# A change to a kernel

A Trainium2 kernel in raw Bass. Each change is traced through the code before it is run; then its result is given, and at the end why.

## The inputs

From the reference program:

~~~python
D_MODEL = 1024
BATCH = 1
SEQ = 1024
DEPTH = 2
DEC_BATCH = 8
DEC_SEQ = 1
PAST_LEN = 4096
PAGE_SIZE = 128
N_EVEN = (DEPTH + 1) // 2
N_ODD = DEPTH // 2
N_MEM = 256
NORM_EPS = 1e-6
RW_HD = 64
RW_W = D_MODEL // 2
RW_HEADS = RW_W // RW_HD
LORA_W = 64
LORA_A = 64
LORA_G = 128
RW_COLS = 3 * RW_W + LORA_W + LORA_A + LORA_G
RW_SPLITS = [RW_W, 2 * RW_W, 3 * RW_W, 3 * RW_W + LORA_W, 3 * RW_W + LORA_W + LORA_A]
RW_LN_EPS = RW_HD * 1e-5
LRU_W = D_MODEL // 2
LRU_BLOCKS = 8
LRU_BD = LRU_W // LRU_BLOCKS
CONV_W = 4
LRU_C = 8.0
AB_COLS = RW_COLS + 2 * LRU_W
MIX_W = RW_W + LRU_W
SB_HD = 64
SB_W = D_MODEL
SB_HEADS = SB_W // SB_HD
Q_BLOCK = 128
SB_BIAS_LO = -8.0
SB_BIAS_HI = -5.0
MEM_HEADS = 4
MEM_W = D_MODEL // 2
MEM_HD = MEM_W // MEM_HEADS
D_FF = -(-8 * D_MODEL // (3 * 256)) * 256
kernel_name = "rwkv7_rglru_stickbreak_hybrid_step"
~~~

The reference program's inputs, by name, type and shape:

~~~text
x_prompt: float32 [1, 1024, 1024]
x_sample: float32 [8, 1, 1024]
state_rwkv_wkv: float32 [1, 8, 8, 64, 64]
state_rwkv_shift: float32 [1, 8, 1792]
state_lru_h: float32 [1, 8, 512]
state_lru_conv: float32 [1, 8, 3, 512]
cache_sb_k: float32 [1, 320, 128, 16, 64]
cache_sb_v: float32 [1, 320, 128, 16, 64]
page_table: int32 [8, 32]
cache_mem_k: float32 [2, 8, 256, 4, 128]
cache_mem_v: float32 [2, 8, 256, 4, 128]
mem_prompt: float32 [1, 256, 1024]
g_mix: float32 [2, 1024]
g_mem: float32 [2, 1024]
g_memkv: float32 [2, 1024]
g_ffn: float32 [2, 1024]
wq_mem: float32 [2, 1024, 512]
wk_mem: float32 [2, 1024, 512]
wv_mem: float32 [2, 1024, 512]
wo_mem: float32 [2, 512, 1024]
qn_mem: float32 [2, 128]
kn_mem: float32 [2, 128]
w_ffn_gate: float32 [2, 1024, 2816]
w_ffn_up: float32 [2, 1024, 2816]
w_ffn_down: float32 [2, 2816, 1024]
w_in_ab: float32 [1, 1024, 2816]
mu_shift: float32 [1, 1792]
rw_w0: float32 [1, 512]
rw_w2: float32 [1, 64, 512]
rw_a0: float32 [1, 512]
rw_a2: float32 [1, 64, 512]
rw_g2: float32 [1, 128, 512]
rw_kk: float32 [1, 512]
rw_ka: float32 [1, 512]
rw_rk: float32 [1, 512]
rw_lnx_w: float32 [1, 512]
rw_lnx_b: float32 [1, 512]
lru_conv_w: float32 [1, 4, 512]
lru_conv_b: float32 [1, 512]
lru_wa: float32 [1, 8, 64, 64]
lru_ba: float32 [1, 512]
lru_wx: float32 [1, 8, 64, 64]
lru_bx: float32 [1, 512]
lru_lambda: float32 [1, 512]
w_out_ab: float32 [1, 1024, 1024]
w_qkv_sb: float32 [1, 1024, 3072]
w_out_sb: float32 [1, 1024, 1024]
sb_bias: float32 [1, 16]
~~~

## The kernel

This version passes the check below. Parts that the changes do not touch are left out, as marked.

~~~python
from contextlib import ExitStack, contextmanager
from collections import namedtuple
import numpy as np
import concourse.bass as bass
from concourse import mybir
F32 = mybir.dt.float32
F32R = mybir.dt.float32r
I32 = mybir.dt.int32
BF16 = mybir.dt.bfloat16
ALU = mybir.AluOpType
ACT = mybir.ActivationFunctionType
AX = mybir.AxisListType
ds = bass.DynSlice
P = 128
D = 1024
DT = D // P
T = 1024
TT = T // P
NS = 8
NT = T + NS
N4 = NT // 4
N3 = NT // 3
PAD = 4
RW = 512
RWT = RW // P
RW_COLS = 1792
RWC_T = RW_COLS // P
# ... lines 28 to 33 left out
HD = 64
C = 64
NC = T // C
MEM = 256
MH = 4
SBH = 16
PAGES = 32
# ... lines 41 to 75 left out
    def link(ins):
        count[0] += 1
        ins.then_inc(sem, 1)
        eng.wait_ge(sem, count[0])
# ... lines 80 to 109 left out
def load_inputs(nc, g, d, ps):
    NG = 2 * (TT + 1)
    with ExitStack() as mem:
# ... lines 113 to 115 left out
        with phase(nc, ("tok_in", TT + 1), "rows_in", "state_in", "turned", "taken_act", "taken_dve", "copied",
# ... lines 117 to 164 left out
            def _(pe):
                for n in range(NG):
# ... lines 167 to 172 left out
                    for k in range(4):
                        kk = 4 * half + k
# ... lines 175 to 204 left out
    return record(sq=squares, rms=stack.enter_context(tensor(nc, "rms", [32 * n, w])))
# ... lines 206 to 227 left out
        last = pe.matmul(ps[:, 3 + c, 0:w], g.ident[0:32 * n, 32 * c:32 * c + 1].to_broadcast([32 * n, P]), room.rms[:, :],
                         start=True, stop=True)
# ... lines 230 to 258 left out
def project(nc, g, ps, tiles, kt, x, takes, gains=None, split=None, reload=None, spill=None, squares=None, early=()):
# ... lines 260 to 347 left out
        act.activation(cols3(dst), banks, ACT.Copy, scale=scale).then_inc(s.taken, 1)
# ... lines 349 to 382 left out
def b_pages(g, b, p):
    at = b * PAGES + p
    return g.pages[0:1, at:at + 1]
def ffn(nc, g, d, ps, layer, N, score=None):
    nb, w = cut(N)
    slots = 6 // nb
    def out_of(q):
        at = (q % slots) * nb
# ... lines 391 to 403 left out
    with ExitStack() as mem:
# ... lines 405 to 418 left out
        with phase(nc, ("w_in", 2), "w_high", "w_low", "product", "gate_taken", "hid_raw", "hid_high", "hid_low", "added",
# ... lines 420 to 531 left out
            def _(pe):
                def spread(b):
                    if b:
                        pe.wait_ge(s.dve_prod, sum(not score_on_pool(x) for x in range(b * PAGES)))
                    else:
                        pe.wait_ge(s.short_in, 16)
                    for n in range(2):
                        last = pe.matmul(ps[:, 6 + n, :], g.ident[0:NS, b:b + 1].to_broadcast([NS, P]), qshort[:, n * 512:(n + 1) * 512],
                                         start=True, stop=True)
                    last.then_inc(s.spread_q, 1)
# ... lines 542 to 574 left out
def samples_ahead(nc, g, d, ps, score):
# ... lines 576 to 593 left out
    with ExitStack() as mem:
# ... lines 595 to 597 left out
        sq, rms = sb("s_squares", [P, DT, NS]), sb("s_rms", [P, NS])
# ... lines 599 to 610 left out
        with phase(nc, ("w_in", AHEAD), "used", "kept_act", "kept_dve", "turned", "made", "squared", "summed", "rooted",
# ... lines 612 to 636 left out
            def _(act):
# ... lines 638 to 644 left out
                for n in range(0, NG, 2):
# ... lines 646 to 652 left out
                    act.activation(part[:, 0, 0:w], ps[:, 0, 0:w], ACT.Copy).then_inc(s.kept_act, 1)
                for half in range(2):
                    act.wait_ge(s.turned, NG - 1 + half)
                    act.activation(qrow[:, half * 512:(half + 1) * 512], ps[0:NS, 6 + half, :], ACT.Copy, scale=HD ** -0.5).then_inc(s.copied, 1)
            @block.vector
            def _(dve):
                def norm(r, gains):
# ... lines 660 to 662 left out
                    dve.tensor_tensor(sq[:, :, :], X8, rms[:, :].unsqueeze(1).to_broadcast([P, DT, NS]), ALU.mult).then_inc(s.scaled, 1)
# ... lines 664 to 668 left out
                for n in range(1, NG, 2):
# ... lines 670 to 677 left out
                    if n + 1 == turned_after["down"]:
                        dve.wait_ge(s.turned, turned_after["down"])
                        dve.tensor_tensor(X8, ps[:, 4, 0:DT * NS].rearrange("p (k b) -> p k b", b=NS), X8, ALU.add).then_inc(s.added, 1)
                        norm(1, COL["g_mix"] + DT)
            @block.tensor
            def _(pe):
# ... lines 684 to 703 left out
                def turn(n):
# ... lines 705 to 708 left out
                    else:
                        bank = {"gate": 2, "up": 3, "down": 4}[kind]
# ... lines 711 to 727 left out
def layer0_mixer(nc, g, d, ps):
    with ExitStack() as mem:
        lru = mem.enter_context(tensor(nc, "lru_gate", [P, LRU_T, NT]))
        big = mem.enter_context(tensor(nc, "rwkv_rows", [P, RWC_T, PAD + NT]))
# ... lines 732 to 755 left out
def store_shift_rows(nc, g, d, ps, big, px):
    with ExitStack() as mem:
        rows = mem.enter_context(tensor(nc, "shift_rows", [16, 5, 512], F32))
        with phase(nc, "turned", "copied", "stored") as (s, block):
# ... lines 760 to 770 left out
            def _(act):
                act.wait_ge(s.turned, 1)
                act.activation(rows[0:9, 0:3, :], ps[0:9, 0:3, :], ACT.Copy).then_inc(s.copied, 1)
                act.activation(rows[0:9, 3, 0:256], ps[0:9, 3, 0:256], ACT.Copy).then_inc(s.copied, 1)
                act.activation(rows[0:11, 4, :], ps[0:11, 4, :], ACT.Copy).then_inc(s.copied, 1)
            @block.sync
            def _(sp):
                flat = rows[:, 0:4, :].rearrange("p a c -> p (a c)")
                sp.wait_ge(s.copied, 3)
# ... lines 780 to 784 left out
def rg_lru(nc, g, d, ps, px, gate, kept, masks):
    par, q = g.par, COL
    with ExitStack() as mem:
# ... lines 788 to 790 left out
        tmp = mem.enter_context(tensor(nc, "lru_tmp", [P, NT], F32))
# ... lines 792 to 794 left out
        with phase(nc, "cleared", "w_in", "padded", "steps", "lam_x", "gated", "lam_exp", "lam_sum", "lam_log", "conv", "gates_a", "gates_x", "gate_sig",
                   "log_a", "decayed", "tanhs", "under_root", "rooted", "gelus", "scanned", "turned", "rows", "stored", "pool_steps") as (s, block):
            @block.gpsimd
            def _(pool):
                pool.memset(wax[:, :, :, :], 0.0).then_inc(s.cleared, 1)
                pool.memset(px[:, :, 0:PAD], 0.0).then_inc(s.padded, 1)
# ... lines 801 to 846 left out
            def _(dve):
# ... lines 848 to 851 left out
                dve.tensor_scalar(lam[:, 1, :], lam[:, 0, :], 1.0, None, ALU.add).then_inc(s.lam_sum, 1)
# ... lines 853 to 863 left out
                for k in range(LRU_T):
# ... lines 865 to 871 left out
                    dve.sem_inc(s.conv, 1)
# ... lines 873 to 876 left out
                for k in range(LRU_T):
                    dve.wait_ge(s.tanhs, k + 1)
                    link(dve.tensor_tensor(tmp[:, :], xc[:, k, :], xc[:, k, :], ALU.mult))
                    dve.scalar_tensor_tensor(gr[:, k, :], tmp[:, :], 1.0, gr[:, k, :], ALU.add, ALU.mult).then_inc(s.under_root, 1)
                    dve.wait_ge(s.under_root, k + 1)
                dve.wait_ge(s.gated, LRU_T)
                for k in range(LRU_T):
# ... lines 884 to 887 left out
                    dve.tensor_tensor(gr[:, k, T:NT], gr[:, k, T:NT], gi[:, k, T:NT], ALU.add).then_inc(s.scanned, 1)
# ... lines 889 to 933 left out
def token_shift(nc, g, d, ps, big, w2a, g2):
    mu = COL["mu_shift"]
    with ExitStack() as mem:
# ... lines 937 to 939 left out
        with phase(nc, "w_in", "steps", "pool_diff", "shifted", "act_steps") as (s, block):
# ... lines 941 to 947 left out
            def _(dve):
# ... lines 949 to 955 left out
                for n, k in enumerate(SHIFT_ORDER):
# ... lines 957 to 964 left out
                    dve.scalar_tensor_tensor(row[:, PAD:PAD + T], change, g.par[:, mu + k:mu + k + 1],
                                             row[:, PAD:PAD + T], ALU.mult, ALU.add).then_inc(s.shifted, 1)
            @block.scalar
            def _(act):
                act.wait_ge(s.shifted, 2)
                act.wait_ge(s.steps, 4)
                act.activation(big[:, 13, PAD:PAD + NT], big[:, 13, PAD:PAD + NT], ACT.Sigmoid).then_inc(s.act_steps, 1)
                act.activation(big[0:64, 12, PAD:PAD + NT], big[0:64, 12, PAD:PAD + NT], ACT.Tanh).then_inc(s.act_steps, 1)
            @block.gpsimd
            def _(pool):
                pool.wait_ge(s.steps, 1)
                for j, n in enumerate(POOL_ROWS):
                    if j >= 2:
                        pool.wait_ge(s.shifted, POOL_ROWS[j - 2] + 1)
                    row = big[:, SHIFT_ORDER[n], :]
# ... lines 980 to 985 stand in the diff
        def sb(name, shape):
            return mem.enter_context(tensor(nc, name, shape, F32))
        names = ["r", "k", "v", "lw", "cum", "a", "kk", "bonus", "e_cum", "e_neg", "e_prev", "tmp"]
        buf = {n: sb(f"pair_{n}", [P, NT]) for n in names}
        rs, ks, vs, lw, cum, a, kk, bonus, e_cum, e_neg, e_prev, tmp = (buf[n] for n in names)
        col = sb("pair_par", [P, 8])
        w2s, g2s = sb("w2_slice", [P, P]), sb("g2_slice", [P, P])
        vec = sb("sample_vec", [P, 5, NS])
        vs8 = sb("sample_v", [P, NS])
        dend = sb("chunk_decay", [P, NC])
        S = sb("state", [P, 1, HD])
        s8 = sb("sample_state", [P, NS, HD])
        t8 = sb("sample_tmp", [P, 2, NS, HD])
        p8 = sb("sample_prod", [P, NS, HD])
        sa = sb("sample_sa", [P, NS])
        s_rows = sb("state_rows_out", [HD, P])
        inv, prod = sb("inverse", [P, T]), sb("level_product", [P, T])
        spare = [g.X[:, :, :].rearrange("p k c -> p (k c)")[:, n * T:(n + 1) * T] for n in range(4)]
        a_tok, b_tok, k_tok, v_tok = spare
        inv_t, lt, mak, mrb, mrk = (x[:, 0:T] for x in (lw, cum, e_cum, e_neg, e_prev))
        gt, hh = kk[:, 0:T], ks[:, 0:T]
        gt_tok, step, added, states = (x[:, 0:T] for x in (cum, e_cum, a, vs))
        def tokm(x):
            return x.rearrange("p (t h c) -> p t h c", t=TT, h=2)
        def halves(x, b):
            return x[:, b * 512:(b + 1) * 512].rearrange("p (n c) -> p n c", c=64)
        def bank(b):
            return ps[:, b, :].rearrange("p (n c) -> p n c", c=64)
# ... lines 1014 to 1023 left out
        with phase(nc, "copied", "pool_ready", "k_scaled", "bonused", "z_made", "a_made", "sig", "dve", "cummed", "exps", "sq", "ssum", "root",
# ... lines 1025 to 1030 left out
            def _(sp):
                states = d.state_rwkv_wkv[0].rearrange("b h v k -> b (h v) k")
                sp.dma_start(s8[:, :, :], states[:, ds(i * P, P), :].rearrange("b p k -> p b k")).then_inc(s.s8_in, 16)
                sp.wait_ge(s.s8_done, 1)
                out_s = d.wkv_s[0].rearrange("b h v k -> b (h v) k")
                sp.dma_start(out_s[:, ds(i * P, P), :].rearrange("b p k -> p b k"), s8[:, :, :]).then_inc(s.stored, 16)
                sp.wait_ge(s.rows_c, 1)
                sp.dma_start(d.wkv_p[0, 0, ds(2 * i, 2), :, :].rearrange("h v k -> v h k"),
                             s_rows[:, :].rearrange("v (h k) -> v h k", h=2)).then_inc(s.stored, 16)
                sp.wait_ge(s.stored, 32)
            @block.gpsimd
            def _(pool):
                pool.tensor_copy(w2s[:, :], w2a[:, ds(i * P, P)]).then_inc(s.copied, 1)
                pool.tensor_copy(col[:, 0:7], par[:, ds(COL["rw_w0"] + i, 7, 4)]).then_inc(s.copied, 1)
                pool.tensor_copy(rs[:, :], big[:, ds(i, 1), PAD:PAD + NT].rearrange("p a c -> p (a c)")).then_inc(s.copied, 1)
                pool.tensor_copy(g2s[:, :], g2[:, ds(i * P, P)]).then_inc(s.copied, 1)
# ... lines 1047 to 1058 stand in the diff
                pool.wait_ge(s.gram_taken, 2)
                for lvl in range(1, 6):
                    if lvl > 1:
# ... lines 1062 to 1067 stand in the diff
                w0, a0, c_kk, c_ka, c_rk, lnw, lnb = (col[:, n:n + 1] for n in range(7))
                link(dve.tensor_copy(ks[:, :], big[:, ds(i + RWT, 1), PAD:PAD + NT].rearrange("p a c -> p (a c)")))
                dve.wait_ge(s.copied, 2)
                link(dve.tensor_scalar(col[:, 7:8], c_ka, -1.0, 1.0, ALU.mult, ALU.add))
                link(dve.tensor_scalar(kk[:, :], ks[:, :], c_kk, None, ALU.mult))
                dve.sem_inc(s.sq, 1)
                dve.wait_ge(s.sig, 1)
                link(dve.tensor_scalar(lw[:, :], lw[:, :], DECAY, None, ALU.mult))
                link(dve.tensor_copy(vec[:, 0, :], lw[:, T:NT]))
# ... lines 1077 to 1079 left out
                dve.sem_inc(s.cummed, 1)
# ... lines 1081 to 1083 left out
                dve.sem_inc(s.k_inverted, 1)
# ... lines 1085 to 1087 left out
                dve.wait_ge(s.copied, 3)
                link(dve.scalar_tensor_tensor(bonus[:, :], rs[:, :], c_rk, ks[:, :], ALU.mult, ALU.mult))
                dve.sem_inc(s.bon, 1)
                dve.wait_ge(s.k_spread, 1)
                link(dve.tensor_tensor(cols4(kk[:, :]), cols4(kk[:, :]), ps[:, 0:4, 0:N4], ALU.mult))
                dve.sem_inc(s.k_scaled, 1)
                dve.wait_ge(s.exps, 3)
                link(dve.tensor_tensor(a[:, :], kk[:, :], a[:, :], ALU.mult))
                link(dve.tensor_tensor(a[:, :], a[:, :], e_neg[:, :], ALU.mult))
                dve.sem_inc(s.ready, 1)
                link(dve.scalar_tensor_tensor(kk[:, :], kk[:, :], -1.0, e_prev[:, :], ALU.mult, ALU.mult))
                dve.sem_inc(s.ready, 1)
                dve.wait_ge(s.bsum, 1)
                dve.wait_ge(s.v_copied, 1)
                dve.tensor_tensor(cols3(bonus[:, :]), bank3(ps, 4), cols3(vs[:, :]), ALU.mult).then_inc(s.bonused, 1)
                for n in (6, 7):
                    dve.wait_ge(s.turned, n + 1)
                    dve.tensor_copy(a_tok[:, (n - 6) * 512:(n - 5) * 512], ps[:, n - 4, :]).then_inc(s.tok_copied, 1)
                idb = g.ident2[:, :].unsqueeze(1).to_broadcast([P, 8, C])
                def masked(n):
                    dst, m = ((lt, 0), (inv, 9), (mak, 0), (mrb, 1), (mrk, 1))[n]
                    for h in two:
                        dve.wait_ge(s.gram, 2 * n + h + 1)
                        dve.tensor_tensor(tokm(dst)[:, :, h, :], ps[:, GRAM_BANK[n] + h, :].rearrange("p (n c) -> p n c", c=64), mask(m),
                                          ALU.mult).then_inc(s.gram_taken, 1)
                masked(0)
                masked(1)
                dve.wait_ge(s.gram_taken, 4)
                for b in two:
                    link(dve.tensor_tensor(halves(inv_t, b), halves(lt, b), mask(3), ALU.mult))
                    link(dve.tensor_tensor(halves(inv_t, b), halves(inv_t, b), idb, ALU.add))
# ... lines 1119 to 1130 stand in the diff
                            dve.wait_ge(s.x_made, 2 * (lvl - 1) + b + 1)
                            dve.tensor_tensor(halves(inv, b), bank(2 + b), halves(inv, b), ALU.add).then_inc(s.x_taken, 1)
                        dve.tensor_tensor(halves(inv_t, b), bank(4 + b), halves(inv_t, b), ALU.add).then_inc(s.xt_taken, 1)
                def take_u(half):
# ... lines 1135 to 1159 stand in the diff
                dve.wait_ge(s.y_taken, 1)
                dve.wait_ge(s.y_made, NC)
                for cp in two:
                    y = tokm(tmp[:, 0:T])[:, :, cp, :]
                    link(dve.tensor_tensor(y, y, bank(2 + cp), ALU.add))
                dve.sem_inc(s.y8, 1)
                dve.wait_ge(s.mean, 1)
                link(dve.scalar_tensor_tensor(cols3(e_cum[:, :]), bank3(ps, 2), -1.0 / HD, cols3(tmp[:, :]), ALU.mult, ALU.add))
                dve.sem_inc(s.cent, 1)
                dve.wait_ge(s.vroot, 1)
                link(dve.reciprocal(e_prev[:, 0:N4], e_prev[:, 0:N4]))
                dve.sem_inc(s.v_inverted, 1)
                dve.wait_ge(s.v_spread, 1)
                link(dve.scalar_tensor_tensor(cols4(e_cum[:, :]), cols4(e_cum[:, :]), lnw, ps[:, 4:8, 0:N4], ALU.mult, ALU.mult))
                link(dve.scalar_tensor_tensor(e_cum[:, :], e_cum[:, :], lnb, bonus[:, :], ALU.add, ALU.add))
                dve.wait_ge(s.gsum, 1)
                row = big[:, ds(i, 1), PAD:PAD + NT].rearrange("p a (n c) -> p (a n) c", n=3)
                link(dve.tensor_tensor(row, bank3(ps, 0), cols3(e_cum[:, :]), ALU.mult))
# ... lines 1178 to 1193 stand in the diff
                act.activation(e_cum[:, :], cum[:, :], ACT.Exp).then_inc(s.exps, 1)
                act.activation(vec[:, 0, :], vec[:, 0, :], ACT.Exp).then_inc(s.exps, 1)
                for n in range(6):
                    act.wait_ge(s.turned, n + 1)
                    dst = (v_tok, k_tok, b_tok)[n // 2]
                    act.activation(dst[:, (n % 2) * 512:(n % 2 + 1) * 512], ps[:, n % 4, :], ACT.Copy).then_inc(s.act_steps, 1)
                for lvl in range(1, 6):
                    for b in two:
                        act.wait_ge(s.p_made, 2 * (lvl - 1) + b + 1)
                        if lvl > 1:
                            act.wait_ge(s.xt_made, 2 * (lvl - 1))
                        act.activation(halves(prod, b), bank(b), ACT.Copy).then_inc(s.p_taken, 1)
                for n, dst in enumerate((gt, prod, gt_tok, hh)):
# ... lines 1207 to 1213 stand in the diff
                act.activation(s_rows[:, :], ps[0:HD, 5, 0:P], ACT.Copy).then_inc(s.rows_c, 1)
                act.wait_ge(s.cent, 1)
                act.activation(e_neg[:, :], e_cum[:, :], ACT.Square).then_inc(s.csq, 1)
                act.wait_ge(s.var, 1)
                act.activation(e_prev[:, 0:N4], ps[:, 5, 0:N4], ACT.Sqrt, scale=1.0 / HD, bias=g.epsc[:, 1:2]).then_inc(s.vroot, 1)
            @block.tensor
            def _(pe):
                def head_sums(x, first, done):
                    for n in range(3):
                        last = pe.matmul(ps[:, first + n, 0:N3], g.blockones[:, :], x[:, n * N3:(n + 1) * N3], start=True, stop=True)
# ... lines 1224 to 1238 left out
                pe.wait_ge(s.copied, 1)
                block_row(w2s[0:64, :], big[0:64, 12, :], 0, s.z_made)
                block_row(w2s[64:128, :], big[64:128, 12, :], 3, s.a_made)
                pe.wait_ge(s.act_steps, 1)
# ... lines 1243 to 1248 left out
                pe.wait_ge(s.v_copied, 1)
                pe.wait_ge(s.k_scaled, 1)
                for n in range(8):
                    src = (vs, ks, a, kk)[n // 2]
                    if n == 2:
                        pe.wait_ge(s.pool_ready, 1)
                    if n in (4, 6):
                        pe.wait_ge(s.ready, n // 2 - 1)
                    if n >= 4:
                        pe.wait_ge(s.act_steps, n - 2)
# ... lines 1259 to 1263 left out
                def products(n):
                    l, r = gram[n]
                    for h in two:
                        hp = slice(64 * h, 64 * h + 64)
                        for c in range(NC):
                            cp, cols = slice(64 * (c % 2), 64 * (c % 2) + 64), slice(c * C, (c + 1) * C)
                            last = pe.matmul(ps[cp, GRAM_BANK[n] + h, (c // 2) * 64:(c // 2 + 1) * 64], l[hp, cols], r[hp, cols],
                                             start=True, stop=True)
                        last.then_inc(s.gram, 1)
                pe.wait_ge(s.bonused, 1)
                products(0)
                pe.wait_ge(s.act_steps, 7)
# ... lines 1276 to 1283 stand in the diff
                        pe.wait_ge(s.x_taken, 2 * (lvl - 1) + b + 1)
                        for at, cp, hp, _, tt, h in blocks(b):
                            m = slice(tt * P + h * 64, tt * P + h * 64 + 64)
# ... lines 1287 to 1292 stand in the diff
                        pe.wait_ge(s.p_taken, 2 * (lvl - 1) + b + 1)
                        pe.wait_ge(s.xt_taken, 2 * (lvl - 1) + b + 1)
                        if lvl < 5:
                            for at, cp, hp, _, tt, h in blocks(b):
                                m = slice(tt * P + h * 64, tt * P + h * 64 + 64)
                                last = pe.matmul(ps[cp, 2 + b, at], inv_t[cp, m], prod[cp, m], start=True, stop=True)
                            last.then_inc(s.x_made, 1)
                        for at, cp, hp, _, tt, h in blocks(b):
                            m = slice(tt * P + h * 64, tt * P + h * 64 + 64)
                            last = pe.matmul(ps[cp, 4 + b, at], prod[cp, m], inv_t[cp, m], start=True, stop=True)
                        last.then_inc(s.xt_made, 1)
                pe.wait_ge(s.xt_taken, 12)
                pe.wait_ge(s.gram_taken, 10)
                for cp in two:
                    cpr = slice(64 * cp, 64 * cp + 64)
                    for tt in range(TT):
                        for h in two:
                            hpr = slice(64 * h, 64 * h + 64)
                            m = slice(tt * P + h * 64, tt * P + h * 64 + 64)
                            last = pe.matmul(ps[hpr, cp, tt * C:(tt + 1) * C], a_tok[cpr, m], inv_t[cpr, m],
                                             start=True, stop=True)
# ... lines 1314 to 1327 stand in the diff
                        for tt in range(TT):
                            for h in two:
                                m = slice(tt * P + h * 64, tt * P + h * 64 + 64)
                                for n, (l, r) in enumerate(pairs):
                                    last = pe.matmul(ps[64 * h:64 * h + 64, first + cp, tt * C:(tt + 1) * C], l[cpr, m], r[cpr, m],
# ... lines 1333 to 1348 stand in the diff
                    for at, cp, hp, cols, tt, h in blocks(half):
                        last = pe.matmul(ps[cp, 4 + h, tt * HD:(tt + 1) * HD], gt[hp, cols], state(2 * tt + (cp.start // 64), h), start=True, stop=True)
                    last.then_inc(s.u_made, 1)
                def chunk_y(c):
                    cpr = slice(64 * (c % 2), 64 * (c % 2) + 64)
                    for h in two:
                        m = slice(c // 2 * P + h * 64, c // 2 * P + h * 64 + 64)
                        y = ps[64 * h:64 * h + 64, 2 + c % 2, c // 2 * C:(c // 2 + 1) * C]
                        pe.matmul(y, v_tok[cpr, m], mrk[cpr, m], start=True, stop=False)
                        last = pe.matmul(y, hh[cpr, m], mrb[cpr, m], start=False, stop=True)
                    last.then_inc(s.y_made, 1)
                pe.wait_ge(s.m_taken, 2)
                pe.wait_ge(s.n_taken, 2)
                pe.wait_ge(s.s_zero, 1)
                for c in range(NC):
                    cols = slice(c * C, (c + 1) * C)
                    if c:
                        pe.wait_ge(s.s_taken, c)
                    for h in two:
                        last = pe.matmul(ps[64 * h:64 * h + 64, 6 + c % 2, 0:HD], step[64 * h:64 * h + 64, cols], state(c, h), start=True, stop=True)
                    last.then_inc(s.s_made, 1)
                    for h in two:
                        last = pe.matmul(ps[64 * h:64 * h + 64, c // 8, (c % 8) * C:(c % 8 + 1) * C], state(c, h), rs[64 * h:64 * h + 64, cols],
# ... lines 1372 to 1377 stand in the diff
                        for n in two:
                            chunk_y(2 * (c - U_AT[0] - 2) + n)
                chunk_u(1)
                pe.wait_ge(s.u_taken, 2)
                for c in range(NC // 2, NC):
                    chunk_y(c)
                pe.wait_ge(s.y_taken, 1)
                pe.wait_ge(s.s_taken, NC)
                pe.transpose(ps[0:HD, 5, 0:P], S[:, 0, :], g.ident[:, :]).then_inc(s.rows_t, 1)
# ... lines 1387 to 1392 left out
                block_row(g2s[:, :], big[:, 13, :], 0, s.gsum)
                pe.wait_ge(s.v_inverted, 1)
                unpack(e_prev, 4, s.v_spread)
def sample_step(dve, link, s, g, ps, s8, t8, p8, sa, vec, vs8, y):
    order = [1, 0, 2, 3, 4]
    def fill(n):
        if n >= 2:
            dve.wait_ge(s.spread_made, n - 1)
# ... lines 1401 to 1415 stand in the diff
        elif n == 1:
            link(dve.tensor_tensor(s8[:, :, :], s8[:, :, :], x, ALU.mult))
        elif n < 4:
            rows = (sa, vs8)[n - 2]
            link(dve.tensor_tensor(p8[:, :, :], x, rows[:, :].unsqueeze(2).to_broadcast([P, NS, HD]), ALU.mult))
            link(dve.tensor_tensor(s8[:, :, :], s8[:, :, :], p8[:, :, :], ALU.add))
        else:
            dve.sem_inc(s.s8_done, 1)
            link(dve.tensor_tensor(p8[:, :, :], s8[:, :, :], x, ALU.mult))
# ... lines 1425 to 1432 stand in the diff
        Q = mem.enter_context(tensor(nc, "mem_q", [P, MH, NT]))
        with ExitStack() as inner:
            KA = inner.enter_context(tensor(nc, "cache_k", [P, NS, 2, 512]))
            mt = inner.enter_context(tensor(nc, "mem_tokens", [P, 2, D]))
            early = [(KA[:, b, :, :], d.cache_mem_k[layer, b].rearrange("(t p) h c -> p t (h c)", p=P)) for b in range(NS)]
            early += [(mt[:, :, :], d.mem_prompt[0].rearrange("(t p) c -> p t c", p=P))]
# ... lines 1439 to 1446 left out
def memory_middle(nc, g, d, ps, layer, Q, KA, mt):
# ... lines 1448 to 1450 left out
    with ExitStack() as mem:
# ... lines 1452 to 1460 left out
        qd, prod = sb("q_diag", [P, 2, MH, P]), sb("products", [P, 2, 512])
# ... lines 1462 to 1470 left out
        with phase(nc, ("w_in", 2), "v_in", "squared", "summed", "rooted", "inverted", "spread", "scaled", "m_sums", "m_rms", "m_rstd",
# ... lines 1472 to 1487 left out
            def _(pool):
                pool.wait_ge(s.scaled, 3 * MH)
                pool.wait_ge(s.m_sums, 10)
                for b in range(NS):
                    if b >= 2:
                        pool.wait_ge(s.s_spread, b - 1)
                    pool.tensor_tensor(qd[:, b % 2, :, :], g.ident[:, :].unsqueeze(1).to_broadcast([P, MH, P]),
                                       Q[:, :, T + b:T + b + 1].to_broadcast([P, MH, P]), ALU.mult).then_inc(s.diag, 1)
            @block.scalar
            def _(act):
                def square(h):
                    if h >= 2:
                        act.wait_ge(s.summed, h - 1)
                    act.activation(work[:, h % 2, :], Q[:, h, :], ACT.Square).then_inc(s.squared, 1)
                def square_mem(t):
                    if t:
                        act.wait_ge(s.m_sums, 1)
                    act.activation(junk, mt[:, t, :], ACT.Square, accum_out=ss[:, t:t + 1]).then_inc(s.m_sums, 1)
# ... lines 1506 to 1515 left out
                for t in range(2):
                    act.wait_ge(s.k_made, t + 1)
                    for h in range(MH):
                        n = 4 * t + h
                        act.wait_ge(s.m_sums, 2 + n)
                        act.activation(junk[:, 0:P], ps[:, t, h * P:(h + 1) * P], ACT.Square, accum_out=ss[:, 4 + n:5 + n]).then_inc(s.m_sums, 1)
# ... lines 1522 to 1524 left out
                for t in range(2):
                    act.activation(kt[:, :, t * P:(t + 1) * P], ps[:, t, :].rearrange("p (h c) -> p h c", h=MH), ACT.Copy).then_inc(s.kt_taken, 1)
                act.wait_ge(s.v_made, 2)
                act.activation(vtok[:, :, :], ps[:, 2:4, :], ACT.Copy).then_inc(s.v_taken, 1)
                def keep_out(u):
                    h, half = u // 4, u % 4 // 2
                    act.wait_ge(s.valued, u + 1)
                    act.activation(Q[:, h, half * 512:(half + 1) * 512], ps[:, 4 + half, :], ACT.Copy).then_inc(s.out, 1)
                for u in range(PAIRS + 3):
# ... lines 1534 to 1544 left out
                    if u == 6:
                        act.wait_ge(s.p_turned, 1)
                        act.activation(pt8[:, :, :], ps[:, 6, MEM:MEM + 2 * NQ].rearrange("p (t n) -> p t n", t=2), ACT.Copy).then_inc(s.p_taken, 1)
                    if u in (7, 8):
                        act.wait_ge(s.s_valued, u - 6)
                        act.activation(prod[:, u - 7, :], ps[:, 6, :], ACT.Copy).then_inc(s.vals_taken, 1)
                    if 1 <= u <= PAIRS:
# ... lines 1552 to 1554 left out
                        act.activation(pt[:, (u - 1) % 2, :], ps[:, 2 + (u - 1) % 2, :], ACT.Copy).then_inc(s.taken, 1)
# ... lines 1556 to 1558 left out
            def _(dve):
# ... lines 1560 to 1573 left out
                for n in range(3):
# ... lines 1575 to 1577 left out
                    for h in range(MH):
                        dve.wait_ge(s.spread, MH * n + h + 1)
# ... lines 1580 to 1589 left out
                def score_sample(b):
# ... lines 1591 to 1593 left out
                    dve.sem_inc(s.s_scored, 1)
                for b in range(NS):
                    score_sample(b)
                for u in range(PAIRS + 1):
# ... lines 1598 to 1601 left out
                    if u:
# ... lines 1603 to 1605 left out
                        dve.tensor_tensor(probs(u - 1), probs(u - 1), st[:, 4:6].unsqueeze(2).to_broadcast([P, 2, MEM]), ALU.mult).then_inc(s.normed, 1)
# ... lines 1607 to 1618 left out
            def _(pe):
                def spread_root(n):
                    pe.wait_ge(s.inverted, n + 1)
                    for h in range(MH):
                        if n:
                            pe.wait_ge(s.scaled, MH * (n - 1) + h + 1)
                        pe.matmul(ps[:, 4 + h, 0:N3], row_to_all(g, 32 * h), rms[:, n * N3:(n + 1) * N3],
                                  start=True, stop=True).then_inc(s.spread, 1)
                def spread_sample(b):
                    pe.wait_ge(s.diag, b + 1)
                    if b >= 2:
                        pe.wait_ge(s.s_scored, b - 1)
                    else:
                        pe.wait_ge(s.scaled, 3 * MH)
                    pe.matmul(ps[:, 6 + b % 2, :], g.ones[:, :], qd[:, b % 2, :, :].rearrange("p h c -> p (h c)"),
                              start=True, stop=True).then_inc(s.s_spread, 1)
# ... lines 1635 to 1692 left out
                def values(u):
                    h, at = u // 4, u % 4
# ... lines 1695 to 1697 left out
                    elif at % 2 == 0:
                        pe.wait_ge(s.out, 2 * (h - 1) + at // 2 + 1)
# ... lines 1700 to 1759 left out
def sb_values(nc, g, d, ps, H, V):
    QC, KP, SLOTS = 256, 2, 3
    NQ, NK = D // QC, DT // KP
    with ExitStack() as mem:
# ... lines 1764 to 1772 left out
        with phase(nc, ("w_in", SLOTS), "w_high", ("w_low", 2), "made", "taken_act", "taken_dve", "rows_taken", "stored") as (s, block):
# ... lines 1774 to 1789 left out
            def low(eng, m):
                q, ks = pair(m)
# ... lines 1792 to 1821 left out
            def _(act):
                def high(m):
                    q, ks = pair(m)
# ... lines 1825 to 1864 left out
def sample_plan():
    plan = {}
    def at(step, what):
# ... lines 1868 to 1876 left out
def sb_attention(nc, g, d, ps, QK, V, cache_logits):
# ... lines 1878 to 1888 left out
    for step in steps:
# ... lines 1890 to 1900 left out
    with ExitStack() as mem:
# ... lines 1902 to 1923 left out
        with phase(nc, ("z", 2), ("z_read", 2), ("broken", 2), ("scanned", 2), ("att", 2), ("t_made", 2), ("t_free", 2), ("pv", 2),
# ... lines 1925 to 2064 left out
            def _(pe):
# ... lines 2066 to 2096 left out
                def values(n):
# ... lines 2098 to 2102 left out
                    at = out_slot(tq) * P
# ... lines 2104 to 2109 left out
                def value_pair(b, n):
# ... lines 2111 to 2117 left out
                    for o in two:
                        at = att[:, b % 2, PAGES - 1 - (2 * n + o):1024:PAGES]
# ... lines 2120 to 2190 left out
def program(nc, d):
# ... lines 2192 to 2194 left out
    with ctx:
        def sb(name, shape, dt=F32):
            return ctx.enter_context(tensor(nc, name, shape, dt))
        g = record(
            X=sb("residual", [P, DT, NT]), ones=sb("ones", [P, P]), ident=sb("ident", [P, P]),
            blockones=sb("blockones", [P, P]), ident2=sb("ident2", [P, 64]), tail=sb("tail", [P, P]),
# ... lines 2201 to 2204 left out
        ps = ctx.enter_context(nc.psum_tensor("ps", [P, 8, 512], F32))
# ... lines 2206 to 2238 left out
~~~

## The check

Each version is built for the chip and then run in the instruction-level simulator with its race detector on. The run must end, and the outputs must be finite and agree with the reference within bounds. A version can fail by a data race, a semaphore race, a deadlock, NaN or inf, wrong values, a read of memory that it has not written, or a refusal by the build. The simulator fills memory that was never written with NaN and refuses most reads of bytes that still belong to an earlier tile.

## Change 1, to the kernel above

~~~diff
--- before.py
+++ after.py
@@ -980,6 +980,7 @@
                     pool.tensor_tensor(pdiff[:, j % 2, :], row[:, PAD - 1:PAD - 1 + T], row[:, PAD:PAD + T], ALU.subtract).then_inc(s.pool_diff, 1)
 GRAM_BANK = (4, 0, 2, 6, 6)
 U_AT = (8, 16)
+SPREAD_BANK = (6, 7, 6, 7, 5)
 def rwkv_pair(nc, g, d, ps, big, w2a, g2, kept, masks, i):
     par = g.par
     with ExitStack() as mem:
@@ -1047,12 +1048,10 @@
                 pool.wait_ge(s.bon, 1)
                 pool.wait_ge(s.exps, 3)
                 pool.tensor_tensor(ks[:, :], ks[:, :], e_neg[:, :], ALU.mult).then_inc(s.pool_ready, 1)
-                pool.tensor_tensor(rs[:, :], rs[:, :], e_cum[:, :], ALU.mult).then_inc(s.pool_ready, 1)
                 pool.tensor_copy(dend[:, :], e_cum[:, C - 1:T:C]).then_inc(s.copied, 1)
                 pool.tensor_copy(vs8[:, :], vs[:, T:NT]).then_inc(s.copied, 1)
-                pool.wait_ge(s.pool_ready, 2)
-                for n, x in ((3, ks), (4, rs)):
-                    pool.tensor_copy(vec[:, n, :], x[:, T:NT]).then_inc(s.copied, 1)
+                pool.wait_ge(s.pool_ready, 1)
+                pool.tensor_copy(vec[:, 3, :], ks[:, T:NT]).then_inc(s.copied, 1)
                 pool.wait_ge(s.ready, 2)
                 for n, x in ((1, kk), (2, a)):
                     pool.tensor_copy(vec[:, n, :], x[:, T:NT]).then_inc(s.copied, 1)
@@ -1062,6 +1061,9 @@
                         pool.wait_ge(s.p_taken, 2 * (lvl - 1))
                     for b in two:
                         pool.tensor_tensor(halves(tmp, b), halves(lt, b), mask(3 + lvl), ALU.mult).then_inc(s.level_t, 1)
+                    if lvl == 1:
+                        pool.wait_ge(s.ready, 3)
+                        pool.tensor_copy(vec[:, 4, :], rs[:, T:NT]).then_inc(s.copied, 1)
             @block.vector
             def _(dve):
                 link = linker(dve, s.dve)
@@ -1119,12 +1121,15 @@
                     link(dve.tensor_tensor(halves(inv, b), halves(inv, b), idb, ALU.add))
                     dve.sem_inc(s.x_taken, 1)
                     dve.sem_inc(s.xt_taken, 1)
-                dve.wait_ge(s.copied, 6)
-                dve.wait_ge(s.pool_ready, 2)
+                link(dve.tensor_tensor(rs[:, :], rs[:, :], e_cum[:, :], ALU.mult))
+                dve.sem_inc(s.ready, 1)
+                dve.wait_ge(s.copied, 5)
+                dve.wait_ge(s.pool_ready, 1)
                 masked(2)
                 masked(3)
-                masked(4)
                 for lvl in range(1, 6):
+                    if lvl == 2:
+                        masked(4)
                     for b in two:
                         dve.wait_ge(s.xt_made, 2 * (lvl - 1) + b + 1)
                         if lvl < 5:
@@ -1135,25 +1140,37 @@
                     dve.wait_ge(s.u_made, half + 1)
                     to = tokm(hh)[:, 4 * half:4 * half + 4, :, :]
                     dve.tensor_tensor(to, ps[:, 4:6, 256 * half:256 * half + 256].rearrange("p h (t c) -> p t h c", c=HD), to, ALU.add).then_inc(s.u_taken, 1)
-                dve.wait_ge(s.copied, 6)
+                fill, use = sample_step(dve, link, s, g, ps, s8, t8, p8, sa, vec, vs8, tmp)
+                dve.wait_ge(s.copied, 10)
+                dve.wait_ge(s.exps, 4)
+                fill(0)
+                fill(1)
                 dve.wait_ge(s.turned, 8)
                 dve.memset(states[:, 0:HD], 0.0).then_inc(s.s_zero, 1)
+                dve.wait_ge(s.s8_in, 16)
+                use(0)
+                fill(2)
+                use(1)
+                fill(3)
+                use(2)
+                fill(4)
                 for cp in two:
                     dve.wait_ge(s.m_made, cp + 1)
-                    dve.tensor_tensor(tokm(step)[:, :, cp, :], bank(cp), idb, ALU.add).then_inc(s.m_taken, 1)
+                    dve.tensor_tensor(tokm(step)[:, :, cp, :], bank(2 + cp), idb, ALU.add).then_inc(s.m_taken, 1)
+                use(3)
                 for cp in two:
                     dve.wait_ge(s.n_made, cp + 1)
-                    dve.tensor_tensor(tokm(added)[:, :, cp, :], bank(2 + cp), dend[:, cp:NC:2].unsqueeze(2).to_broadcast([P, TT, HD]),
+                    dve.tensor_tensor(tokm(added)[:, :, cp, :], bank(cp), dend[:, cp:NC:2].unsqueeze(2).to_broadcast([P, TT, HD]),
                                       ALU.mult).then_inc(s.n_taken, 1)
                 dve.wait_ge(s.n_taken, 2)
                 dve.wait_ge(s.s_zero, 1)
-                dve.wait_ge(s.s8_in, 16)
-                sample_step(dve, link, s, g, ps, s8, t8, p8, sa, vec, vs8, tmp)
                 for c in range(NC):
                     dve.wait_ge(s.s_made, c + 1)
                     after = states[:, (c + 1) * HD:(c + 2) * HD] if c + 1 < NC else S[:, 0, :]
                     dve.scalar_tensor_tensor(after, ps[:, 6 + c % 2, 0:HD], dend[:, c:c + 1],
                                              tokm(added)[:, c // 2, c % 2, :], ALU.mult, ALU.add).then_inc(s.s_taken, 1)
+                    if c == 2:
+                        use(4)
                     if c == U_AT[0] + 1:
                         take_u(0)
                 take_u(1)
@@ -1178,16 +1195,16 @@
             @block.scalar
             def _(act):
                 w0, a0 = col[:, 0:1], col[:, 1:2]
-                act.wait_ge(s.sq, 1)
-                act.activation(tmp[:, :], kk[:, :], ACT.Square).then_inc(s.act_steps, 1)
-                act.activation(vs[:, :], big[:, ds(i + 2 * RWT, 1), PAD:PAD + NT].rearrange("p a c -> p (a c)"), ACT.Copy).then_inc(s.v_copied, 1)
                 act.wait_ge(s.copied, 2)
                 act.wait_ge(s.z_made, 1)
                 act.activation(cols3(lw[:, :]), bank3(ps, 0), ACT.Sigmoid, bias=w0).then_inc(s.sig, 1)
+                act.wait_ge(s.sq, 1)
+                act.activation(tmp[:, :], kk[:, :], ACT.Square).then_inc(s.act_steps, 1)
                 act.wait_ge(s.a_made, 1)
                 act.activation(cols3(a[:, :]), bank3(ps, 3), ACT.Sigmoid, bias=a0).then_inc(s.sig, 1)
                 act.wait_ge(s.ssum, 1)
                 act.activation(tmp[:, 0:N4], ps[:, 6, 0:N4], ACT.Sqrt).then_inc(s.root, 1)
+                act.activation(vs[:, :], big[:, ds(i + 2 * RWT, 1), PAD:PAD + NT].rearrange("p a c -> p (a c)"), ACT.Copy).then_inc(s.v_copied, 1)
                 act.wait_ge(s.cummed, 1)
                 act.activation(e_neg[:, :], cum[:, :], ACT.Exp, scale=-1.0).then_inc(s.exps, 1)
                 act.activation(e_prev[:, :], e_prev[:, :], ACT.Exp).then_inc(s.exps, 1)
@@ -1207,7 +1224,7 @@
                     for b in two:
                         act.wait_ge(s.g_made, 2 * n + b + 1)
                         to = tokm(dst)[:, :, b, :] if n == 0 else halves(dst, b)
-                        act.activation(to, bank((0, 2, 6, 4)[n] + b), ACT.Copy).then_inc(s.g_taken, 1)
+                        act.activation(to, bank((0, 2, 0, 4)[n] + b), ACT.Copy).then_inc(s.g_taken, 1)
                 act.wait_ge(s.ys_made, NC)
                 act.activation(tmp[:, 0:T].rearrange("p (b c) -> p b c", b=2), ps[:, 0:2, :], ACT.Copy).then_inc(s.y_taken, 1)
                 act.wait_ge(s.rows_t, 1)
@@ -1276,8 +1293,6 @@
                 products(1)
                 pe.wait_ge(s.tok_copied, 2)
                 products(2)
-                pe.wait_ge(s.pool_ready, 2)
-                products(3)
                 for lvl in range(1, 6):
                     for b in two:
                         pe.wait_ge(s.level_t, 2 * (lvl - 1) + b + 1)
@@ -1287,6 +1302,10 @@
                             last = pe.matmul(ps[cp, b, at], tmp[cp, m], inv[cp, m], start=True, stop=True)
                         last.then_inc(s.p_made, 1)
                     if lvl == 1:
+                        pe.wait_ge(s.ready, 3)
+                        products(3)
+                        pe.wait_ge(s.gram_taken, 6)
+                    if lvl == 2:
                         pe.wait_ge(s.gram_taken, 8)
                         products(4)
                     for b in two:
@@ -1314,14 +1333,27 @@
                     last.then_inc(s.g_made, 1)
                 pe.wait_ge(s.act_steps, 7)
                 pe.wait_ge(s.tok_copied, 2)
-                for n, (l, r) in enumerate(((mak, v_tok), (inv_t, a_tok), (inv_t, prod))):
+                def spread_sample(n):
+                    pe.wait_ge(s.spread, n + 1)
+                    if n >= 2:
+                        pe.wait_ge(s.spread_used, n - 1)
+                    pe.matmul(ps[:, SPREAD_BANK[n], :], g.blockones[:, :], t8[:, n % 2, :, :].rearrange("p b k -> p (b k)"),
+                              start=True, stop=True).then_inc(s.spread_made, 1)
+                def dense(n, l, r):
                     for b in two:
-                        if n == 2:
-                            pe.wait_ge(s.g_taken, 3 + b)
+                        if n:
+                            pe.wait_ge(s.g_taken, n + b)
                         for at, cp, hp, _, tt, h in blocks(b):
                             m = slice(tt * P + h * 64, tt * P + h * 64 + 64)
-                            last = pe.matmul(ps[cp, (2, 6, 4)[n] + b, at], l[cp, m], r[cp, m], start=True, stop=True)
+                            last = pe.matmul(ps[cp, (2, 0, 0, 4)[n] + b, at], l[cp, m], r[cp, m], start=True, stop=True)
                         last.then_inc(s.g_made, 1)
+                dense(0, mak, v_tok)
+                spread_sample(0)
+                spread_sample(1)
+                pe.wait_ge(s.g_taken, 2)
+                dense(1, inv_t, a_tok)
+                spread_sample(2)
+                dense(3, inv_t, prod)
                 def by_parity(first, pairs, done):
                     for cp in two:
                         cpr = slice(64 * cp, 64 * cp + 64)
@@ -1333,16 +1365,12 @@
                                                      start=n == 0, stop=n == len(pairs) - 1)
                         last.then_inc(done, 1)
                 pe.wait_ge(s.g_taken, 6)
-                by_parity(0, [(gt_tok, b_tok)], s.m_made)
+                by_parity(2, [(gt_tok, b_tok)], s.m_made)
+                spread_sample(3)
                 pe.wait_ge(s.g_taken, 8)
-                by_parity(2, [(k_tok, v_tok), (b_tok, hh)], s.n_made)
-                for n in range(5):
-                    pe.wait_ge(s.spread, n + 1)
-                    if n >= 2:
-                        pe.wait_ge(s.spread_used, n - 1)
-                    pe.matmul(ps[:, 6 + n % 2, :], g.blockones[:, :], t8[:, n % 2, :, :].rearrange("p b k -> p (b k)"),
-                              start=True, stop=True).then_inc(s.spread_made, 1)
-                pe.wait_ge(s.spread_used, 5)
+                by_parity(0, [(k_tok, v_tok), (b_tok, hh)], s.n_made)
+                spread_sample(4)
+                pe.wait_ge(s.spread_used, 4)
                 def state(c, h):
                     return states[64 * h:64 * h + 64, c * HD:(c + 1) * HD]
                 def chunk_u(half):
@@ -1372,6 +1400,7 @@
                                          start=True, stop=True)
                     last.then_inc(s.ys_made, 1)
                     if c == U_AT[0]:
+                        pe.wait_ge(s.spread_used, 5)
                         chunk_u(0)
                     if U_AT[0] + 2 <= c < U_AT[0] + 6:
                         pe.wait_ge(s.u_taken, 1)
@@ -1401,15 +1430,9 @@
         link(dve.tensor_tensor(t8[:, n % 2, :, :], g.ident2[:, :].unsqueeze(1).to_broadcast([P, NS, HD]),
                                vec[:, order[n], :].unsqueeze(2).to_broadcast([P, NS, HD]), ALU.mult))
         dve.sem_inc(s.spread, 1)
-    def spread(n):
+    def use(n):
         dve.wait_ge(s.spread_made, n + 1)
-        return ps[:, 6 + n % 2, :].rearrange("p (b k) -> p b k", k=HD)
-    dve.wait_ge(s.exps, 4)
-    dve.wait_ge(s.copied, 10)
-    fill(0)
-    fill(1)
-    for n in range(5):
-        x = spread(n)
+        x = ps[:, SPREAD_BANK[n], :].rearrange("p (b k) -> p b k", k=HD)
         if n == 0:
             link(dve.tensor_tensor(p8[:, :, :], s8[:, :, :], x, ALU.mult))
             link(dve.tensor_reduce(sa[:, :], p8[:, :, :], AX.X, ALU.add))
@@ -1425,8 +1448,7 @@
             link(dve.tensor_reduce(y[:, T:NT], p8[:, :, :], AX.X, ALU.add))
             dve.sem_inc(s.y8, 1)
         dve.sem_inc(s.spread_used, 1)
-        if n + 2 < 5:
-            fill(n + 2)
+    return fill, use
 PAIRS = MH * TT // 2
 def memory_attention(nc, g, d, ps, layer):
     with ExitStack() as mem:
~~~

### Trace

1. The diff, hunk by hunk.
- `SPREAD_BANK = (6, 7, 6, 7, 5)` is new: the PSUM bank for each sample spread.
- Pool: the `rs *= e_cum` multiply goes; `vec[:, 4]` is copied later, after the level 1 masks and `ready` 3. Touches `copied`, `pool_ready`.
- DVE: takes over the `rs` multiply and a third `ready`; waits become `copied` 5 and `pool_ready` 1; `masked(4)` moves into level 2.
- DVE: `sample_step` is split into `fill`/`use`, interleaved with `step` and `added`; the m and n banks swap (2+cp, cp).
- ACT: Square and the `vs` copy move; `gt_tok` is taken from banks 0,1.
- PE: `products(3)` to level 1, `products(4)` to level 2; `dense`, `spread_sample`, new banks and waits.
- `sample_step` returns `fill, use`.

2. Pool's `copied` count. w2s 1, col 2, rs 3, g2s 4, dend 5, vs8 6, `vec[3]` 7, `vec[1]` and `vec[2]` 8 and 9, `vec[4]` 10. The total is still 10, so `dve.wait_ge(s.copied, 10)` before `fill(0)` covers every vec row that Pool writes. `vec[:, 0, :]` is covered by `exps` 4. The Trainium skill (ScalarE/VectorE/GpSimdE queues are strict FIFO, in the PSUM page) gives issue order. Its GPSIMD page warns that different cores may trail across instructions, but each of these copies keeps every partition on its own core, and the DVE waits on counted completions.

3. Does `copied` 5 protect what `copied` 6 did? `masked(2)` writes `mak`, which is `e_cum[:, 0:T]`. Readers of `e_cum` are `dend` (count 5) and the new DVE multiply, which is inside `link`, so it has completed. Count 6 is `vs8`, reading `vs[:, T:NT]`; `states` is `vs[:, 0:T]`, so no later write hits it. `masked(3)` writes `e_neg`, whose Pool reader is the `ks` multiply, `pool_ready` 1. Closed.

4. The moved `rs` multiply. Inputs: `rs` from copy 3, waited by `dve.wait_ge(s.copied, 3)`; `e_cum` from `exps` 3, waited earlier. The former reader, `bonus`, is linked on the DVE. Readers afterwards: `products(3)` after `ready` 3, `products(4)` later on PE, Pool's `vec[4]` after `ready` 3, and the `ys` matmuls much later. Both inputs start at partition 0 in SBUF, so the quadrant rule for two SBUF inputs is not touched. `ready` is raised only by the DVE in printed lines: 1, 2, then 3; PE's earlier waits are 1 and 2. No printed wait for `pool_ready` 2 remains.

5. Can Pool, DVE and PE cycle at level 1? Pool issues `level_t` 1 and 2 before waiting for `ready` 3. The DVE reaches `ready` 3 after `gram_taken` 4, which needs `products(0)` and `products(1)` only. Then it needs `copied` 5 and `pool_ready` 1, which Pool gives before its `gram_taken` 2 wait. PE issues p for b=0,1, waits `ready` 3, issues `products(3)` (`gram` 7, 8), then waits `gram_taken` 6, given by `masked(2)` from `gram` 5, 6. No cycle.

6. Level 1 and 2 banks. `products(3)` goes to banks 6,7, x to 2+b, xt to 4+b. Bank 2,3 hold `products(2)` until `masked(2)`; `pe.wait_ge(s.gram_taken, 6)` precedes x. Banks 4,5 held `products(0)`, taken before `xt_taken` 1. At level 2 PE issues p (needs `x_taken` 3, 4 from the DVE's level 1), then waits `gram_taken` 8, so `masked(3)` has emptied 6,7, then issues `products(4)`. The DVE calls `masked(4)` at the head of level 2, waiting on `gram` 9, 10; PE emits those before any level 2 xt. Levels 3 to 5 add nothing. `gram` and `gram_taken` keep the order n = 0..4, ending at 10. Closed.

7. ACT's new order. `sig` 1 needs `copied` 2 and `z_made`; Square then needs `sq` 1, raised by the DVE before it waits for `sig`. PE writes a into banks 3 to 5 before `act_steps` 1, so `a_made` does not depend on ACT. The root needs `ssum`, the sums of that Square. Is `vs` late for anyone? DVE and PE wait on `v_copied`; Pool's `vs8` has no such wait, but waits for `exps` 3, raised by ACT instructions issued after the `vs` copy on the strict FIFO queue. `act_steps` still counts Square as 1 and the six turned copies as 2 to 7.

8. The g banks. gt: banks 0,1, `g_made` 1, 2. `dense(0)`: bank 2+b, `g_made` 3, 4; ACT takes `prod` from 2+b. Then `g_taken` 2 and `dense(1)`: bank 0+b, `g_made` 5, 6; ACT index 2 reads bank 0+b. `dense(3)` waits `g_taken` 3+b, bank 4+b, `g_made` 7, 8; ACT reads 4+b. Writers and readers agree. Rewriting banks 0,1 needs gt taken in both, which `pe.wait_ge(s.g_taken, 2)` gives.

9. m and n. `by_parity(2, ...)` follows `g_taken` 6, beyond `prod`'s 4, so banks 2,3 are empty. `by_parity(0, ...)` follows `g_taken` 8, beyond the 6 that empties `gt_tok` from 0,1. The DVE reads `bank(2 + cp)` for m and `bank(cp)` for n. Writing `step` over `mak` (both `e_cum`) comes after `m_made`, which follows `dense(0)` on PE, whose matmuls complete in program order. The loop's `ys` in 0,1 and `chunk_y` in 2,3 start after `m_taken` 2 and `n_taken` 2.

10. Spreads. Sample 0: bank 6, sample 1: bank 7, last held by `products(4)`; `gram_taken` 10 was waited. Sample 2: bank 6, `spread_used` 1. Sample 3: bank 7, `spread_used` 2. Sample 4: bank 5, `spread_used` 3; ACT's `hh` read there is done by `g_taken` 8. `t8` slots: `fill(2)`, `fill(3)`, `fill(4)` wait `spread_made` 1, 2, 3, so the slot's matmul has finished.

11. Does the interleaving block? DVE order: fill 0,1, use 0, fill 2, use 1, fill 3, use 2, fill 4, m, use 3, n, loop. PE order: sample 0, 1, `dense(1)`, sample 2, `dense(3)`, m, sample 3, n, sample 4. Sample 2 needs fill 2 and use 0; use 2 needs sample 2; sample 3 needs fill 3 and use 1; use 3 needs sample 3, before which PE needs only `g_taken` 6 from ACT; sample 4 needs fill 4 and use 2. ACT's takes need only `g_made`. PE then needs `spread_used` 4, given by use 3. Each is met.

12. The state loop. `s_made` uses bank 6 + c%2: samples 2 and 3 were used by `spread_used` 4. `use(4)` runs after c = 2 on bank 5, where PE writes nothing until `chunk_u(0)` at c = 8, behind `spread_used` 5. PE at c = 3 waits only on `s_taken` 3, already issued, so c = 3..8 proceed. At c = 9 `take_u(0)` follows as before.

13. Does `use(4)` still suit its readers? `s8_done` is raised after `s8` was finished under `link`. It writes `tmp[:, T:NT]`; ACT's `y_taken` copy writes `tmp[:, 0:T]`, disjoint. `y8` reaches 1 here and 2 after the final adds, the same total. `s8_in` 16 is waited before `use(0)`. Each PSUM read by the DVE is a single PSUM tensor input.

14. Weighing: no fault was found. The riskiest new access is `spread_sample(4)` into bank 5 beside `hh` and `chunk_u`; `pe.wait_ge(s.g_taken, 8)` closes it before and `pe.wait_ge(s.spread_used, 5)` after. A hidden wait for `pool_ready` 2 would be the residual danger, in lines left out. The forecast is a pass.

Verdict before the run: it passes the check (chance of passing: 88 in 100).

### Result

The version passed the check.

## Why change 1 passed

A near version failed with a data race:

~~~text
PsumBankConflict: PSUM bank conflict (core 0): PE WRITE(ps) and the earlier DVE READ(ps) both use PSUM bank 2, partitions 0-31, and nothing orders them: the earlier instruction is DVE instruction #168 and engine PE is only synchronized with DVE instructions through #167.
Prior Instruction I-3113 : DVE TensorTensor wait:S[gram]>=5 out=[dt.float32@pair_e_cum_56_set:[[1032, 128], [128, 8], [1, 64]]] in=[dt.float32@ps_set+1024:[[4096, 128], [1, 512]], dt.float32@masks_37_set:[[1152, 128], [0, 8], [1, 64]]] op=AluOpType.mult  update:S[gram_taken]++1
[cut]
~~~

From that version to this one:

~~~diff
--- before.py
+++ after.py
@@ -1305,4 +1305,5 @@
                         pe.wait_ge(s.ready, 3)
                         products(3)
+                        pe.wait_ge(s.gram_taken, 6)
                     if lvl == 2:
                         pe.wait_ge(s.gram_taken, 8)
~~~

In the passing kernel `products(2)` leaves banks 2 and 3 to `masked(2)`, and level 1's x matmuls write `ps[cp, 2 + b, at]` there. The old level 1 wait, `pe.wait_ge(s.gram_taken, 8)`, stood before those matmuls and so covered counts 5 and 6 of `masked(2)` too. The change moves that wait and `products(4)` to level 2. The added `pe.wait_ge(s.gram_taken, 6)` after `products(3)` keeps x behind both reads.

The near version lacks exactly that line. Its message names DVE instruction #168, waiting `gram` 5, reading `ps_set+1024` (1024 / 512 = bank 2) and writing `pair_e_cum`: the first half of `masked(2)`. PE is ordered only through #167. Its remaining waits there, `ready` 3, `p_taken` and `xt_taken` 1 and 2, are met without that read: the DVE raises `ready` 3 and those `xt_taken` counts before `masked(2)`, and ACT gives `p_taken`. The PE write is cut from the message; it is likely the level 1 x matmul with b = 0.

The rule that decides it is in the message and in the Trainium skill's PSUM page: two engines on one bank and quadrant need an order.

On a chip. No chip run of this version is shown, and a pass in the simulator leaves that open.

The trace in hindsight. The forecast was right. Step 6 decided it: it placed `products(2)` in banks 2 and 3, x at 2+b, and quoted `pe.wait_ge(s.gram_taken, 6)` as the separator.

Step 12 is false in "so c = 3..8 proceed": only c = 3 is released by `s_taken` 3. PE at c = 4 needs `s_taken` 4, which the DVE gives after `use(4)`. No cycle follows, because `spread_sample(4)` is issued before the loop and `use(4)` can finish.

Step 14 ranked bank 5 as riskiest; the near run shows bank 2 was a real one. Its doubt about an unseen `pool_ready` 2 wait rested on left-out lines, and the pass settles it for the simulator.

To carry over. When a wait on a cumulative count is moved later along with the block it served, list every smaller count it also covered, and check that the next writer of each of those PSUM banks still waits for its reader.
